# Redistribution of the later modulation rows over the steps, with a dynamic split between the two pools, deferred folding of finished row sums, and last-head attention hooks moved one unit later

A Trainium2 kernel in Tile, reviewed for correctness before it was run.

## The reference

~~~python
import jax
import jax.numpy as jnp
from jax import lax
import numpy as np
D_MODEL = 2048
BATCH = 1
SEQ = 512
DEPTH = 2
N_MIXERS = 2
N_RET_LAYERS = (DEPTH + 1) // 2
N_MLA_LAYERS = DEPTH // 2
EPS = 1e-6
ROPE_BASE = 10000.0
BLOCK = 128
RET_HEADS = 8
RET_DK = D_MODEL // RET_HEADS
RET_DV = 2 * RET_DK
RET_WIDTH = RET_HEADS * RET_DV
RET_QK = RET_HEADS * RET_DK
RET_IN = 2 * RET_QK + 2 * RET_WIDTH
MLA_HEADS = 16
MLA_NOPE = 128
MLA_ROPE = 64
MLA_V = 128
MLA_Q_RANK = 512
MLA_KV_RANK = 512
MLA_WIDTH = MLA_HEADS * MLA_V
MLA_IN = MLA_Q_RANK + MLA_KV_RANK + MLA_ROPE + MLA_WIDTH
kernel_name = "hybrid_retention_mla_adaln"
def rmsnorm(x, g):
    xf = x.astype(jnp.float32)
    y = xf * lax.rsqrt(jnp.mean(xf * xf, axis=-1, keepdims=True) + EPS)
    return (y * g.astype(jnp.float32)).astype(x.dtype)
def rope(x, pos):
    d = x.shape[-1]
    inv_freq = ROPE_BASE ** (-jnp.arange(0, d, 2, dtype=jnp.float32) / d)
    ang = pos.astype(jnp.float32)[:, :, None, None] * inv_freq
    cos = jnp.cos(ang).astype(x.dtype)
    sin = jnp.sin(ang).astype(x.dtype)
    x1, x2 = x[..., : d // 2], x[..., d // 2:]
    return jnp.concatenate([x1 * cos - x2 * sin, x2 * cos + x1 * sin], axis=-1)
def chunkwise_retention(q, k, v):
    B, S, H, _ = q.shape
    nc = S // BLOCK
    log_gamma = jnp.log1p(-jnp.exp2(-5.0 - jnp.arange(H, dtype=jnp.float32)))
    idx = jnp.arange(BLOCK, dtype=jnp.float32)
    diff = idx[:, None] - idx[None, :]
    d_intra = jnp.where(diff >= 0, jnp.exp(log_gamma[:, None, None] * jnp.maximum(diff, 0.0)), 0.0)
    xi = jnp.exp(log_gamma[:, None] * (idx + 1.0))[None, :, :, None]
    zeta = jnp.exp(log_gamma[:, None] * (BLOCK - 1.0 - idx))[None, :, :, None]
    chunk_decay = jnp.exp(log_gamma * BLOCK)[None, :, None, None]
    def to_chunks(t):
        return t.astype(jnp.float32).reshape(B, nc, BLOCK, H, t.shape[-1]).transpose(1, 0, 3, 2, 4)
    def step(state, inp):
        qi, ki, vi = inp
        scores = jnp.einsum('bhnd,bhmd->bhnm', qi, ki) * d_intra
        inner = jnp.einsum('bhnm,bhmv->bhnv', scores, vi)
        cross = jnp.einsum('bhnd,bhdv->bhnv', qi, state) * xi
        state = state * chunk_decay + jnp.einsum('bhmd,bhmv->bhdv', ki, vi * zeta)
        return state, inner + cross
    state0 = jnp.zeros((B, H, q.shape[-1], v.shape[-1]), jnp.float32)
    _, out = lax.scan(step, state0, (to_chunks(q), to_chunks(k), to_chunks(v)))
    return out.transpose(1, 0, 3, 2, 4).reshape(B, S, H, v.shape[-1])
def retention_branch(h, pos, w_in, gn_g, w_out):
    B, S, _ = h.shape
    proj = h @ w_in
    q, k, v, g = jnp.split(proj, [RET_QK, 2 * RET_QK, 2 * RET_QK + RET_WIDTH], axis=-1)
    q = rope(q.reshape(B, S, RET_HEADS, RET_DK), pos)
    k = rope(k.reshape(B, S, RET_HEADS, RET_DK), pos) * (RET_DK ** -0.5)
    v = v.reshape(B, S, RET_HEADS, RET_DV)
    y = chunkwise_retention(q, k, v)
    mu = jnp.mean(y, axis=-1, keepdims=True)
    var = jnp.mean(jnp.square(y - mu), axis=-1, keepdims=True)
    y = (y - mu) * lax.rsqrt(var + EPS)
    y = (y.reshape(B, S, RET_WIDTH) * gn_g.astype(jnp.float32)).astype(h.dtype)
    return (jax.nn.silu(g) * y) @ w_out
def causal_block_attention(q, k, v):
    B, S, H, dq = q.shape
    nb = S // BLOCK
    scale = dq ** -0.5
    qb = q.reshape(B, nb, BLOCK, H, dq).transpose(1, 0, 3, 2, 4)
    kt = k.transpose(0, 2, 1, 3)
    vt = v.transpose(0, 2, 1, 3)
    key_pos = jnp.arange(S)
    def one_block(args):
        i, qi = args
        s = jnp.einsum('bhqd,bhkd->bhqk', qi, kt).astype(jnp.float32) * scale
        qpos = i * BLOCK + jnp.arange(BLOCK)
        s = jnp.where(key_pos[None, :] <= qpos[:, None], s, -1e30)
        p = jax.nn.softmax(s, axis=-1).astype(vt.dtype)
        return jnp.einsum('bhqk,bhkd->bhqd', p, vt)
    o = lax.map(one_block, (jnp.arange(nb), qb))
    return o.transpose(1, 0, 3, 2, 4).reshape(B, S, H, v.shape[-1])
def mla_branch(h, pos, w_in, q_norm_g, w_uq, kv_norm_g, w_ukv, w_out):
    B, S, _ = h.shape
    proj = h @ w_in
    cq, ckv, k_rope, g = jnp.split(
        proj, [MLA_Q_RANK, MLA_Q_RANK + MLA_KV_RANK, MLA_Q_RANK + MLA_KV_RANK + MLA_ROPE], axis=-1)
    q = (rmsnorm(cq, q_norm_g) @ w_uq).reshape(B, S, MLA_HEADS, MLA_NOPE + MLA_ROPE)
    q = jnp.concatenate([q[..., :MLA_NOPE], rope(q[..., MLA_NOPE:], pos)], axis=-1)
    kv = (rmsnorm(ckv, kv_norm_g) @ w_ukv).reshape(B, S, MLA_HEADS, MLA_NOPE + MLA_V)
    k_nope, v = kv[..., :MLA_NOPE], kv[..., MLA_NOPE:]
    k_rope = rope(k_rope[:, :, None, :], pos)
    k = jnp.concatenate([k_nope, jnp.broadcast_to(k_rope, (B, S, MLA_HEADS, MLA_ROPE))], axis=-1)
    o = causal_block_attention(q, k, v).reshape(B, S, MLA_WIDTH)
    return (jax.nn.silu(g) * o) @ w_out
def setup_inputs(seed: int = 0) -> dict:
    key = jax.random.key(seed)
    ks = jax.random.split(key, 18)
    def w(k, shape, fan_in, gain=1.0):
        return jax.random.normal(k, shape, jnp.float32) * (gain * fan_in ** -0.5)
    def gain(k, shape):
        return 1.0 + 0.05 * jax.random.normal(k, shape, jnp.float32)
    x = jax.random.normal(ks[0], (BATCH, SEQ, D_MODEL), jnp.float32)
    c = jax.random.normal(ks[1], (BATCH, D_MODEL), jnp.float32)
    start = jax.random.randint(ks[2], (BATCH, 1), 0, 1024, dtype=jnp.int32)
    positions = start + jnp.arange(SEQ, dtype=jnp.int32)[None, :]
    return {
        "x": x,
        "c": c,
        "positions": positions,
        "ada_w": w(ks[3], (DEPTH, D_MODEL, 3 * D_MODEL), D_MODEL, 0.5),
        "ada_b": 0.01 * jax.random.normal(ks[4], (DEPTH, 3 * D_MODEL), jnp.float32),
        "norm_g": gain(ks[5], (DEPTH, D_MODEL)),
        "ret_w_in": w(ks[6], (N_RET_LAYERS, D_MODEL, RET_IN), D_MODEL),
        "ret_gn_g": gain(ks[7], (N_RET_LAYERS, RET_WIDTH)),
        "ret_w_out": w(ks[8], (N_RET_LAYERS, RET_WIDTH, D_MODEL), RET_WIDTH),
        "mla_w_in": w(ks[9], (N_MLA_LAYERS, D_MODEL, MLA_IN), D_MODEL),
        "mla_q_norm_g": gain(ks[10], (N_MLA_LAYERS, MLA_Q_RANK)),
        "mla_w_uq": w(ks[11], (N_MLA_LAYERS, MLA_Q_RANK, MLA_HEADS * (MLA_NOPE + MLA_ROPE)), MLA_Q_RANK),
        "mla_kv_norm_g": gain(ks[12], (N_MLA_LAYERS, MLA_KV_RANK)),
        "mla_w_ukv": w(ks[13], (N_MLA_LAYERS, MLA_KV_RANK, MLA_HEADS * (MLA_NOPE + MLA_V)), MLA_KV_RANK),
        "mla_w_out": w(ks[14], (N_MLA_LAYERS, MLA_WIDTH, D_MODEL), MLA_WIDTH),
        "final_norm_g": gain(ks[15], (D_MODEL,)),
    }
def reference(x, c, positions, ada_w, ada_b, norm_g, ret_w_in, ret_gn_g, ret_w_out,
              mla_w_in, mla_q_norm_g, mla_w_uq, mla_kv_norm_g, mla_w_ukv, mla_w_out,
              final_norm_g):
    c_act = jax.nn.silu(c)
    for i in range(DEPTH):
        mod = (c_act @ ada_w[i] + ada_b[i])[:, None, :]
        shift, scale, gate = jnp.split(mod, 3, axis=-1)
        h = rmsnorm(x, norm_g[i]) * (1.0 + scale) + shift
        j = i // N_MIXERS
        if i % N_MIXERS == 0:
            y = retention_branch(h, positions, ret_w_in[j], ret_gn_g[j], ret_w_out[j])
        else:
            y = mla_branch(h, positions, mla_w_in[j], mla_q_norm_g[j], mla_w_uq[j],
                           mla_kv_norm_g[j], mla_w_ukv[j], mla_w_out[j])
        x = x + gate * y
    return rmsnorm(x, final_norm_g)
_drawn_inputs = setup_inputs
def setup_inputs(seed=0):
    import zlib
    import numpy as np
    out = dict(_drawn_inputs(seed))
    spreads = {}
    factors = {'ada_b': 5.757,
     'norm_g': 2.897,
     'ret_gn_g': 5.685,
     'mla_q_norm_g': 8.0,
     'mla_kv_norm_g': 8.0}
    for name, (base, spread) in spreads.items():
        noise = np.random.default_rng([zlib.crc32(name.encode()), seed]).standard_normal(out[name].shape)
        drawn = base * np.exp(spread * noise) if base else spread * noise
        out[name] = jnp.asarray(drawn.astype(out[name].dtype))
    for name, factor in factors.items():
        out[name] = (out[name] * factor).astype(out[name].dtype)
    return out
~~~

## The kernel before

This version passed the check below.

Parts that the change does not touch are left out, as marked.

~~~python
import math
from contextlib import ExitStack, contextmanager
import concourse.bass as bass
import concourse.tile as tile
from concourse import mybir
from concourse.masks import make_causal_mask, make_identity
from concourse._compat import with_exitstack
F32 = mybir.dt.float32
F32R = mybir.dt.float32r
I32 = mybir.dt.int32
AF = mybir.ActivationFunctionType
ALU = mybir.AluOpType
AX = mybir.AxisListType
P = 128
T = 512
NT = T // P
D = 2048
KD = D // P
EPS = 1e-6
RH = 8
MH = 16
def rope_frequencies(d):
# ... lines 23 to 25 left out
def shape_constants():
# ... lines 27 to 29 left out
    rot[:, 1] = np.tile(rope_frequencies(64), 4)
    rot[:, 2] = np.tile(np.repeat(np.array([-1.0, 1.0], np.float32), 32), 2)
# ... lines 32 to 62 left out
):
    nc = tc.nc
    PE, ACT, DVE, POOL = nc.tensor, nc.scalar, nc.vector, nc.gpsimd
# ... lines 66 to 68 left out
    base = ctx.enter_context(tc.tile_pool(name="base", bufs=1))
    psum = ctx.enter_context(tc.tile_pool(name="psum", bufs=4, space=bass.MemoryType.PSUM))
    dram = ctx.enter_context(tc.tile_pool(name="dram", bufs=1, space=bass.MemoryType.DRAM))
    qk_d = dram.tile([RH * T, T], F32, name="qk_d")
    v_d = dram.tile([RH * T, T], F32, name="v_d")
    g_d = dram.tile([RH * T, T], F32, name="g_d")
    x1_d = dram.tile([D, T], F32, name="x1_d")
    sg2_d = dram.tile([D, T], F32, name="sg2_d")
    o2_d = dram.tile([D, T], F32, name="o2_d")
    c_d = dram.tile([1, D], F32, name="c_d")
    def big(name, dt=F32R):
        return base.tile([P, 2, T], dt, tag="big", bufs=16, name=name)
    def k4(name, dt=F32R):
        return base.tile([P, 2, T], dt, tag="k4", bufs=8, name=name)
    def k4b(name, dt=F32R):
        return base.tile([P, 2, T], dt, tag="k4b", bufs=4, name=name)
    def tmp(name, shape=(P, T)):
        return base.tile(list(shape), F32, tag="tmp", bufs=6, name=name)
    def acc(name):
        return psum.tile([P, T], F32, tag="acc", bufs=4, name=name)
    def aux(name):
        return psum.tile([P, T], F32, tag="aux", bufs=4, name=name)
    def small(name, n=1):
        return base.tile([P, n], F32, tag="small", bufs=24, name=name)
    ident = base.tile([P, P], F32, name="ident")
    make_identity(nc, ident)
    mask = base.tile([P, P], F32, name="mask")
    make_causal_mask(nc, mask, mask_val=-1e30)
    ones = base.tile([P, P], F32, name="ones")
    DVE.memset(ones, 1.0)
    few = base.tile([P, 2 * NT], F32, name="few")
# ... lines 100 to 110 left out
    def load_w(parts, a, b, name, later=None, where=None, halved=False):
        raw = base.tile([P, a, b], F32, tag="raw", bufs=3, name=f"{name}_raw")
# ... lines 113 to 119 left out
        return hi, lo
    def rows(w, u, n, c0, cn):
        return w[u * n * P : (u + 1) * n * P, c0 : c0 + cn].rearrange("(k p) n -> p k n", p=P)
    def whole(raw):
        return raw
    def mm3(o, lhs, rhs, first, last, seeded=False):
        PE.matmul(o, lhs[0], rhs[0], start=first and not seeded, stop=False, skip_group_check=seeded)
        PE.matmul(o, lhs[0], rhs[1], start=False, stop=False, skip_group_check=seeded)
        return PE.matmul(o, lhs[1], rhs[0], start=False, stop=last, skip_group_check=seeded)
    def chunk(units, banks, lhs, rhs, evac, tail=1, order=None, seeded=False):
        nu, nb = len(units), len(banks)
        order = order or range(nb)
        def emit(w, kts, ki, b, first, last):
            mm3(banks[b], lhs(w, ki, kts[ki], b), rhs(w, ki, kts[ki], b), first, last, seeded)
        for ui, (load, kts) in enumerate(units[: nu - tail]):
# ... lines 135 to 164 left out
    vcol = base.tile([P, P + 56], F32, name="vcol")
# ... lines 166 to 172 left out
    EVEN, ASIDE = 16, 0
    def pair_tile(pool, tag, name):
        return pool.tile([P, 2 * 1024 + EVEN], F32R, tag=tag, bufs=1, name=name)
    a_col, b_col, gate_c, ready, n_pairs = [], [], [], {}, [0]
    for i in range(3):
        ready[i] = pair_tile(base, f"pair{i}", f"pair_{i}")
        if i < 2:
            for cols, name in ((a_col, "a_col"), (b_col, "b_col"), (gate_c, "gate_c")):
                cols.append(base.tile([P, KD], F32, name=f"{name}{i}"))
# ... lines 182 to 189 left out
    def two_tiles(where, shape, name, at=EVEN):
        if where is None:
            return parts_of(next_pair(name), shape, at)
        return [base.tile(list(shape), F32R, tag=t, bufs=n, name=f"{name}_{i}") for i, (t, n) in enumerate(where)]
# ... lines 194 to 209 left out
    def rot(pool, name):
        return pool.tile([P, T], F32, tag="rot", bufs=2, name=name)
    def rotary_tables(cos, sin, col, signed, name, queue):
        pos_i = base.tile([P, T], I32, tag="tmp", bufs=6, name=f"{name}_pi")
# ... lines 214 to 251 left out
    l0 = tc.tile_pool(name="l0", bufs=1)
# ... lines 253 to 260 left out
    NU = KD // 2
# ... lines 262 to 269 left out
    def first_load(kind, u):
        cn = 512
        where = (("k4b", 4), ("k4b", 4)) if kind == "g" else None
        raw = big(f"{kind}0_{u}_raw", F32) if u == 0 else base.tile(
# ... lines 274 to 284 left out
    def load_mod(kt, s):
        aw = l0p.tile([P, D], F32, tag="aw", bufs=4, name=f"aw_{kt}_{s}")
# ... lines 287 to 324 left out
    def swap(old, new):
        if old is not None:
            partial[old] = []
            for b, ps in enumerate(banks[old]):
                keep = l0p.tile([P, T], F32, tag="part", bufs=5, name=f"part_{old}_{len(loaded)}_{b}")
# ... lines 330 to 352 left out
    A_, V_, T_, S_ = (getattr(mybir.EngineType, e) for e in ("Activation", "DVE", "PE", "SP"))
# ... lines 354 to 364 left out
    H = T // 2
    def sums_tile(n, more):
        shape = [P, 2, 2, H]
        if n < 8:
            return base.tile(shape, F32R, tag="k4", bufs=8, name=f"sums_{n}")
        if n < 12:
            return base.tile(shape, F32R, tag="k4b", bufs=4, name=f"sums_{n}")
        return more(shape, f"sums_{n}")
    def form_sums(u, acts, sums, staged, more, late=False, apart=False):
# ... lines 374 to 380 left out
        DVE.tensor_sub(f[1][:, 1, :], o[:, :H], f[0][:, 1, :])
        def part():
            for i in range(2):
                s = sums[2 * u + i] = sums_tile(u + 8 * i if apart else 2 * u + i, more)
# ... lines 385 to 388 left out
    def staged0(name):
        f = base.tile([P, 4, H], F32, tag="k4b", bufs=4, name=name)
# ... lines 391 to 408 left out
    c_all = l0p.tile([P, D], F32, name="c_all")
# ... lines 410 to 417 left out
    bias1 = l0p.tile([P, KD], F32, name="bias1")
# ... lines 419 to 430 left out
    def diagonal(t):
        diags.append(l0p.tile([P, P], F32, tag="diag", bufs=4, name=f"x_diag{t}"))
        DVE.tensor_scalar(out=diags[t], in0=ident, scalar1=norm[t], scalar2=None, op0=ALU.mult)
    tables_d = dram.tile([4 * P, T], F32, name="tables_d")
# ... lines 435 to 551 left out
    for u in range(1, NU):
# ... lines 553 to 572 left out
        else:
            first_raw = base.tile([P, 2, T], F32, tag="raw", bufs=3, name="qk1_0_r")
# ... lines 575 to 599 left out
    lp = tc.tile_pool(name="lp", bufs=1)
    lpp = lp.__enter__()
    own_ready = [pair_tile(lpp, "own", "own_pair")]
    def keep_rows(ps, dst_d, r0, name, func=AF.Identity, own=None):
        st = lpp.tile([P, T], F32, tag="st", bufs=2, name=name) if own is None else own(name)
# ... lines 605 to 614 left out
    class Step:
        def __init__(self, load=None, prepare=None, multiply=None, follow=None, rows=0, sums=None):
            self.units = [(load, prepare)] if load else []
            self.multiply, self.follow = multiply, follow or (lambda: None)
            self.rows, self.sums = rows, sums
            self.beside = {"load": [], "early": [], "form": [], "multiply": []}
    def plain_steps(nu, kn, parts, cn, name, take, n, lhs, rhs, evac, seeded=False, halved=0, **kw):
        banks = {}
        def step(u):
            w = {}
            def load():
                w["raw"] = base.tile([P, kn, cn], F32, tag="raw", bufs=3, name=f"{name}_{u}_r")
# ... lines 627 to 652 left out
    def turns(raw_tags, own):
        n = [0, 0]
        def raw_tile(shape, name):
            n[0] += 1
            pool, tag, bufs = raw_tags[n[0] % len(raw_tags)]
            return pool().tile(shape, F32, tag=tag, bufs=bufs, name=f"{name}_r")
# ... lines 659 to 661 left out
        return raw_tile, part_tiles
    def seven_steps(h, block, form, raw_tile, part_tiles, finish, rows):
        at = EVEN
        x_, s_, y_, z_, m1, m4, m5 = ([None] * 2 for _ in range(7))
# ... lines 666 to 675 left out
        def step(second, u):
# ... lines 677 to 728 left out
            def follow():
# ... lines 730 to 738 left out
                if second and u == KD // 2 - 1:
                    finish(x_, s_, y_, m4, m5)
            return Step(load, prepare, multiply, follow, rows=rows(second, u))
        return [step(second, u) for second in (False, True) for u in range(KD // 2)]
    def seven_rows_steps(name, load_half, acts, sums, raw_tile, part_tiles, finish, rows, level=((False, 0),)):
        x_, s_, y_, z_, m1, m4, m5 = ([] for _ in range(7))
        def moving(n, p):
# ... lines 746 to 766 left out
        def step(second, u):
            n = f"{name}_{int(second)}{u}"
            w = {}
            ats = (EVEN if (second, u) in level else ASIDE, ASIDE)
            def load():
                w["o"] = w["e"] = None
                for key, odd_ in (("o", 1), ("e", 0)) if second else (("e", 0), ("o", 1)):
                    js = (1,) if second and key == "e" else (0, 1)
                    w[key] = raw_tile([P, 2, T] if len(js) == 2 else [P, T], f"{n}{key}")
                    v = w[key] if len(js) == 2 else w[key].rearrange("p (i n) -> p i n", i=2)
                    for c, j in enumerate(js):
                        nc.sync.dma_start(v[:, :, c * H : (c + 1) * H], load_half(u, odd_, j))
# ... lines 779 to 818 left out
            def follow():
# ... lines 820 to 826 left out
                if second and u == NU7 - 1:
                    finish(x_[0], s_[0], y_[0], m4[0], m5[0])
            return Step(load, prepare, multiply, follow, rows=rows(second, u))
        NU7 = KD // 4
        return [step(second, u) for second in (False, True) for u in range(NU7)]
    def heads_steps(h):
        wvg = w_ret_in[:, 4096:12288].rearrange("k (j n) -> k j n", j=2)
        def finish(x_, s_, y_, m4, m5):
            for b in range(2):
                keep_rows(x_[b], v_d, h * T + b * P, f"v{h}_st{b}")
            for b in range(2):
                keep_rows(s_[b], g_d, h * T + b * P, f"g{h}_st{b}", AF.Silu, tmp)
            for b in range(2):
                r0 = h * T + (2 + b) * P
                DVE.tensor_add(m4[b], m4[b], y_[b])
                POOL.dma_start(v_d[r0 : r0 + P, :], m4[b])
                DVE.tensor_add(m5[b], m5[b], y_[b])
                ACT.activation(m5[b], m5[b], AF.Silu)
                POOL.dma_start(g_d[r0 : r0 + P, :], m5[b])
        return seven_steps(
            h, lambda kt, j: wvg[kt * P : (kt + 1) * P, j, h * T : (h + 1) * T],
            lambda n, u, b: form(hT, sums1, n, u, b), *turns1, finish,
            lambda second, u: int(second and (u % 2 == 1 or (h > 1 and u in (2, 4)))),
        )
    sums2 = {}
    turns1 = turns(
        ((lambda: lpp, "own_r", 3), (lambda: base, "raw", 3)),
        lambda name: own_ready.pop() if own_ready else pair_tile(lpp, "own", name),
    )
    def staged1(name):
        f = lpp.tile([P, 4, H], F32, tag="own_r", bufs=3, name=name)
        return f[:, 0:2, :], f[:, 2:4, :]
    def more1(shape, name):
        return lpp.tile(shape, F32R, tag="sums", bufs=4, name=name)
    def qk_parts_of(h):
        return lambda u: qk_parts(h, u)
    def in_turn(i):
        return None if i % 2 else tmp
    def qk_steps(h):
# ... lines 866 to 868 left out
        def finish(x, s, y, m4, m5):
            def store(j, half, t):
                r0 = (4 * h + 2 * j) * P
                POOL.dma_start(
                    qk_d[r0 : r0 + 2 * P, half * H : (half + 1) * H].rearrange("(b p) n -> p b n", p=P),
                    t.rearrange("p (b n) -> p b n", b=2),
                )
            for j, ps in enumerate((x, s)):
                st = lpp.tile([P, T], F32, tag="st", bufs=2, name=f"qk{h}_st{j}")
# ... lines 878 to 882 left out
        return seven_rows_steps(
            f"qk{h}", load_half, hT, sums1, *turns1, finish, lambda second, u: int(second and u < 2),
        )
    steps = []
    for h in range(1, RH):
        if h == 1:
            steps += plain_steps(
                8, 2, qk_parts_of(h), 512, f"qk{h}", aux, 4,
                lambda w, ki, kt, b: w_block(w, ki, b), lambda w, ki, kt, b: act_row(hT[kt]),
                lambda b, ps: keep_rows(ps, qk_d, (4 + b) * P, f"qk1_st{b}", own=in_turn(b)),
                sums=lambda u: {0: 2, 1: 3, 2: 4, 4: 5, 5: 6, 6: 7}.get(u),
            )
        elif h < 6:
            steps += qk_steps(h)
        steps += heads_steps(h)
    def later_modulation(pieces, silu_c, pool, buffers):
        n = 0
        for i, sect, part in pieces:
            name = f"mod_{i}_{sect}_{part}"
            mc = base.tile([P, 2, 8], F32, tag="mod_c", bufs=2, name=f"{name}_c")
            for b in range(8):
                for j in range(2):
                    tag, bufs = buffers[n % len(buffers)]
                    n += 1
                    aw = pool.tile([P, 2, T], F32, tag=tag, bufs=bufs, name=f"{name}_{b}{j}")
                    r0 = sect * D + (8 * part + b) * P
                    nc.sync.dma_start(
                        aw, ada_t[i, r0 : r0 + P, j * 1024 : (j + 1) * 1024].rearrange("p (a n) -> p a n", a=2)
                    )
                    def add(aw=aw, j=j, b=b, mc=mc, what=(i, sect, part)):
                        DVE.scalar_tensor_tensor(
                            out=aw, in0=aw, scalar=1.0, in1=silu_c[j], op0=ALU.mult, op1=ALU.mult,
                            accum_out=mc[:, j, b : b + 1],
                        )
                        if b == 7 and j == 1:
                            use_modulation(*what, mc)
                    yield add
    def use_modulation(i, sect, part, mc):
        both = small(f"mod_{i}_{sect}_{part}_s", 8)
        DVE.tensor_add(both, mc[:, 0, :], mc[:, 1, :])
        if sect == 2:
            cols = slice(part * 8, part * 8 + 8)
            DVE.tensor_add(gate_c[i][:, cols], both, gate_bias[i][:, cols])
        else:
            modulate(i, both if sect == 0 else None, both if sect == 1 else None, part * 8, 8)
    def load_c(pool, tag, bufs):
        halves_ = [pool.tile([P, 2, T], F32, tag=tag, bufs=bufs, name=f"c_{tag}{j}") for j in range(2)]
        for j, half in enumerate(halves_):
            nc.sync.dma_start(
                half.rearrange("p a n -> p (a n)"),
                c_d[0:1, j * 1024 : (j + 1) * 1024].rearrange("o n -> (o n)").partition_broadcast(P),
            )
# ... lines 935 to 938 left out
    def token_factors(ps, n0, n, name):
        r = rsqrt(ps[:, n0 : n0 + n], n, 1.0 / D, name)
        diag = tmp(f"{name}_diag")
        for t in range(n):
            DVE.tensor_scalar(
                out=diag[:, t * P : (t + 1) * P], in0=ident, scalar1=r[:, t : t + 1], scalar2=None, op0=ALU.mult
            )
        return diag
# ... lines 947 to 950 left out
    def l1_tile(tag, bufs, name, shape=(P, T), dt=F32):
        return pools["l1"].tile(list(shape), dt, tag=tag, bufs=bufs, name=name)
    def odd(name):
        n_odd[0] += 1
        return l1_tile("odd1" if n_odd[0] > 2 else "odd0", 2, name, (P, 2, T), F32R)
    n_odd = [0]
    rotary, o1_in = [], {}
# ... lines 958 to 964 left out
    def retention(h, own, own2=None):
        raws, sg, qk, v, s_hl, aside, ys, yn = {}, [], [], [], [], {}, [], []
        def fetch(key, tag, src_d, r0):
            raws[key] = l1_tile(tag, 4, f"{key}_{h}_r")
            nc.sync.dma_start(raws[key], src_d[r0 : r0 + P, :])
        def load_qk(n):
            for j in range(2):
# ... lines 972 to 982 left out
        def rope(n, j):
            dst = (own2 or own)(f"qk_{h}_{n}_{j}p")
            rope_half(raws[f"qk{n}0"], raws[f"qk{n}1"], j == 1, dst, f"rope_{h}_{n}_{j}")
            qk.append(dst)
# ... lines 987 to 1019 left out
        def group_norm():
# ... lines 1021 to 1029 left out
            DVE.scalar_tensor_tensor(
                out=nmr, in0=stats.rearrange("p (i s) -> p i s", s=2)[:, :, 0], scalar=-1.0, in1=r,
                op0=ALU.mult, op1=ALU.mult,
            )
            for i in range(NT):
# ... lines 1035 to 1048 left out
        def form_input():
            for j, ps in enumerate(aside["yT"]):
# ... lines 1051 to 1055 left out
                if h == 0:
                    f = tmp(f"y2_{h}_{j}")
                    DVE.scalar_tensor_tensor(out=f, in0=ps, scalar=gn, in1=sg[j], op0=ALU.mult, op1=ALU.mult)
                    ACT.copy(hj, f)
                    DVE.tensor_sub(lj, f, hj.bitcast(F32))
                else:
                    ACT.activation(hj, ps, AF.Identity, scale=gn)
                    DVE.scalar_tensor_tensor(
                        out=lj, in0=ps, scalar=gn, in1=hj.bitcast(F32), op0=ALU.mult, op1=ALU.subtract
                    )
        return [
# ... lines 1067 to 1080 left out
        ]
    def place(pieces, block, first):
        for i, piece in enumerate(pieces):
            for kind, fn in piece.items():
                block[first + i].beside[kind].append(fn)
    def light(block, which):
        for i in which:
            block[i].rows += 1
    block = []
    for h in (6, 7):
        block += plain_steps(
            8, 2, qk_parts_of(h), 512, f"qk{h}", acc, 4,
            lambda w, ki, kt, b: w_block(w, ki, b), lambda w, ki, kt, b: act_row(hT[kt]),
            lambda b, ps, h=h: keep_rows(
                ps, qk_d, (4 * h + b) * P, f"qk{h}_st{b}",
                own=tmp,
            ),
        )
    n_p = len(steps)
    steps += block
    heads = [retention(0, k4), retention(1, k4, odd)]
    x1 = []
    NU1 = 4
    def x1_block(b, r):
        if not x1:
            x1.extend(k4(f"x1_{j}", F32) for j in range(KD // 2))
        kt = 4 * r + b
        return x1[kt // 2][:, kt % 2, :]
    o1_banks = {}
    def seed(n, r, t):
        o1_banks[n, r, t] = (aux if n == 3 and r in (1, 2) else acc)(f"o1_{n}_{r}_{t}")
        if n > 0:
            ACT.copy(o1_banks[n, r, t], x1_block(t, r))
    def keep_sums(n, r, t):
        ACT.copy(x1_block(t, r), o1_banks[n, r, t])
# ... lines 1116 to 1120 left out
    def x1_out(r, b, half=None):
# ... lines 1122 to 1125 left out
        DVE.scalar_tensor_tensor(
            out=v, in0=o1_banks[3, r, b][:, cols], scalar=gate_c[0][:, kt : kt + 1], in1=o1_res[b, r][:, cols],
            op0=ALU.mult, op1=ALU.add,
        )
        if half != 0:
# ... lines 1131 to 1138 left out
    def o1_unit(n, r, u, kn, cn, where=None):
        w = []
        def load():
            w.append(base.tile([P, kn, cn], F32, tag="raw", bufs=3, name=f"o1_{n}_{r}_{u}_r"))
            nc.sync.dma_start(w[0], rows(w_ret_out[2 * n * T : 2 * (n + 1) * T], u, kn, r * T, cn))
        def prepare():
            hl = two_tiles(where, [P, kn, cn], f"o1_{n}_{r}_{u}_p", ASIDE if kn == 1 and u > 3 else EVEN)
            split(w[0], *hl)
            w[:] = hl
        return w, (load, prepare)
    def o1_product(n, w, kt, ki, b, r, c0=0, cols=slice(0, T), last=False):
        a = [p[:, kt % 2, cols] for p in o1_in[n, kt // 2]]
        o = o1_banks[n, r, b][:, cols]
        first = n == 0 and kt == 0
        for i, j in ((0, 0), (0, 1), (1, 0)):
            PE.matmul(
                o, w[i][:, ki, c0 + b * P : c0 + (b + 1) * P], a[j], start=first and i + j == 0, stop=last and i == 1,
                skip_group_check=True,
            )
    def round_steps(n, r, done):
        res = []
        for u in range(NU1):
# ... lines 1161 to 1163 left out
            def multiply(u=u, w=w):
# ... lines 1165 to 1167 left out
                for ki, t in order:
                    if (n, r, t) not in o1_banks:
                        seed(n, r, t)
                    o1_product(n, w, 2 * u + ki, ki, t, r, last=u == NU1 - 1 and ki == 1)
            def follow(u=u):
                if u == NU1 - 1:
# ... lines 1174 to 1177 left out
        return res
    def go_on(n, r, after):
        def done(t):
            if after is None:
                o1_banks[n + 1, r, t] = o1_banks[n, r, t]
                return
            keep_sums(n, r, t)
            seed(n, after, t)
        return done
    for n in range(3):
        block = []
        cols = range(4) if n % 2 == 0 else range(3, -1, -1)
        for r, after in zip(cols, [*cols[1:], None]):
            block += round_steps(n, r, go_on(n, r, after))
        heads += [retention(2 * n + 2 + i, big) for i in range(2)]
        light(block, (0, 2, 3, 4, 6, 7, 10, 11, 12, 14, 15, 0, 3, 7, 11, 15))
        steps += block
    def outs(r, blocks, half=None):
        late = None
        for b in blocks:
            add = x1_out(r, b, half)
            if late is not None:
                late()
            late = add
        late()
    block = round_steps(3, 3, lambda b: None) + round_steps(3, 2, lambda b: None)
    block[3].follow = lambda: outs(3, range(4))
    def second_out():
        outs(2, range(4))
        for b in range(4):
            seed(3, 1, b)
    block[7].follow = second_out
    wide = [
        o1_unit(
# ... lines 1212 to 1217 left out
    for u in range(4):
# ... lines 1219 to 1221 left out
        step.multiply = lambda u=u: [o1_product(3, wide[u][0], u, 0, b, r, r * T) for r, b in order]
        block.append(step)
    def tail_block(r, b, half):
        for u in range(4, 8):
# ... lines 1226 to 1237 left out
    def h2_pair(u, half):
        cols = slice(half * H, (half + 1) * H)
        sides = []
        for kt in (2 * u, 2 * u + 1):
            t = tmp(f"h2f_{half}_{kt}")[:, :H]
            DVE.scalar_tensor_tensor(
                out=t, in0=x1[u][:, kt % 2, cols], scalar=a_col[1][:, kt : kt + 1], in1=norm2["r", half][:, cols],
                op0=ALU.mult, op1=ALU.mult,
            )
            if h2[kt] is None:
# ... lines 1248 to 1251 left out
        def lows():
            for kt, t, hi, lo in sides:
                DVE.scalar_tensor_tensor(
                    out=lo, in0=t, scalar=b_col[1][:, kt : kt + 1], in1=hi.bitcast(F32), op0=ALU.add, op1=ALU.subtract
                )
        return lows
    def h2_pairs(*which):
        late = None
        for u, half in which:
            lows = h2_pair(u, half)
            if late is not None:
# ... lines 1263 to 1266 left out
    def out_behind(r, b, half):
        late_sums.append(x1_out(r, b, half))
        if len(late_sums) > 1:
            late_sums.pop(0)()
    def tail0():
        for b in range(4):
# ... lines 1273 to 1290 left out
    def tail3():
# ... lines 1292 to 1300 left out
        queued(out_behind, 0, 3, 1)
        queued(late_sums.pop(0))
    for i, (multiply, follow) in enumerate(
        (
# ... lines 1305 to 1307 left out
    ):
        step = Step(multiply=multiply, follow=follow)
        step.units = [wide[u][1] for u in (6, 7)] if i == 0 else []
        block.append(step)
    def write_whole(b):
        some = o1_in[3, 0][0]
        o1_banks[3, 2, b] = aux(f"o1_3_2_{b}")
        PE.matmul(o1_banks[3, 2, b], some[:, 0, 0:P], some[:, 0, :], start=True, stop=True)
    for b in range(4):
        block[2].beside["multiply"].append(lambda b=b: write_whole(b))
        block[3].beside["form"].append(lambda b=b: ACT.copy(o1_banks[3, 2, b], x1_block(b, 2)))
        block[5].beside["form"].append(lambda b=b: seed(3, 0, b))
        block[0].beside["load"].append(lambda b=b: load_residual(3, b, "vr"))
        block[2].beside["load"].append(lambda b=b: load_residual(2, b, "ld"))
        block[5].beside["load"].append(lambda b=b: load_residual(0, b, "vr"))
        block[9].beside["load"].append(lambda b=b: load_residual(1, b, "ld"))
    steps += block
    for h, pieces in enumerate(heads):
        place(pieces, steps, n_p + 16 * (h // 2) + 4 * (h % 2))
    mla_tables = []
    def next_tables():
# ... lines 1329 to 1342 left out
    def l2_tile(tag, bufs, name, shape=(P, T), dt=F32):
        return pools["l2"].tile(list(shape), dt, tag=tag, bufs=bufs, name=name)
# ... lines 1345 to 1369 left out
    def kr_load():
        kr["raw"] = base.tile([P, KD, 64], F32, tag="raw", bufs=3, name="kr_raw")
        nc.sync.dma_start(kr["raw"], w_mla_in[:, 1024:1088].rearrange("(k p) n -> p k n", p=P))
    def kr_prepare():
        kr["w"] = [base.tile([P, 8, 2, 64], F32R, tag="k4b", bufs=4, name=f"kr_w{i}") for i in range(2)]
# ... lines 1375 to 1440 left out
    qn_s = base.tile([P, 16], F32, name="qn_s")[:, :NT]
# ... lines 1442 to 1511 left out
    NPR = MH // 2
# ... lines 1513 to 1537 left out
    def unit_load(kind, pr, u):
        cn = 384 if kind == "uq" else 512
        raw = unit_raw[kind, pr, u] = base.tile([P, 2, cn], F32, tag="raw", bufs=3, name=f"{kind}_{pr}_{u}_r")
# ... lines 1541 to 1607 left out
    def part_values(pr, j):
        v = base.tile([P, 2, 2, 256], F32R, tag="big", bufs=16, name=f"v2_{pr}_{j}")
        heads2[pr]["v", j] = v
        return parted(heads2[pr]["uv", j].rearrange("p (t n) -> p t n", t=2), v[:, :, 0, :], v[:, :, 1, :])
    def attend(h):
# ... lines 1613 to 1622 left out
        def exps(i):
# ... lines 1624 to 1633 left out
            DVE.tensor_reduce(out=nb[i], in_=ps[i][:, :n], axis=AX.X, op=ALU.max, negate=True)
            ACT.activation(p_[i][:, :n], ps[i][:, :n], AF.Exp, bias=nb[i], accum_out=side["sm"][:, i : i + 1])
        def reciprocals():
            side["rs"] = small(f"rs_{h}", NT)
            DVE.reciprocal(side["rs"], side["sm"])
        def normalise():
            for i in range(NT):
# ... lines 1641 to 1643 left out
                else:
                    DVE.tensor_scalar(out=v, in0=v, scalar1=r, scalar2=None, op0=ALU.mult)
        place = [(0, 0), (1, 0), (2, 0), (1, 384)]
        def transposes():
# ... lines 1648 to 1675 left out
    gate_sums = [base.tile([P, 2, 8], F32, tag="mod_c", bufs=2, name=f"gate_sums{i}") for i in range(2)]
    def gate_load(part, n):
        j, b = n // 8, n % 8
        if b == 0:
            half = gate_c_half[j] = big(f"c_gate{part}{j}", F32)
            nc.sync.dma_start(
                half.rearrange("p a n -> p (a n)"),
                c_d[0:1, j * 1024 : (j + 1) * 1024].rearrange("o n -> (o n)").partition_broadcast(P),
            )
        aw = l2_tile("bw", 2, f"mod_gate_{part}{b}{j}", (P, 2, T))
        r0 = 2 * D + (8 * part + b) * P
        nc.sync.dma_start(aw, ada_t[1, r0 : r0 + P, j * 1024 : (j + 1) * 1024].rearrange("p (a n) -> p a n", a=2))
        return aw, part, j, b, gate_c_half[j]
    def gate_sum(aw, part, j, b, c_half):
        DVE.scalar_tensor_tensor(
            out=aw, in0=aw, scalar=1.0, in1=c_half, op0=ALU.mult, op1=ALU.mult,
            accum_out=gate_sums[part][:, j, b : b + 1],
        )
        if (j, b) == (1, 7):
            use_modulation(1, 2, part, gate_sums[part])
    def attention_step(pr):
        nx = pr + 1
# ... lines 1698 to 1758 left out
            queued(gate_sum, *sums[j])
            queued(queued(part_values, nx, j))
        if here:
            queued(va1)
            queued(re1)
    def krope_parts():
        krope.append(big("kr"))
        split(kr["f"], krope[0][:, 0, :], krope[0][:, 1, :])
    first = Step(multiply=lambda: (queued(krope_parts), attention_step(-1)))
    first.units = [unit("ukv", 0, 0)]
    steps[-1].units += [unit("uq", 0, u) for u in range(2)]
    steps.append(first)
    for pr in range(NPR - 1):
        steps.append(Step(multiply=lambda pr=pr: attention_step(pr)))
    def all_rows():
        pieces = [(0, 2, 0), (0, 2, 1), (1, 0, 0)]
        yield from later_modulation(pieces, load_c(lpp, "bm", 2), lpp, [("bw", 2)])
        while "l1" not in pools:
            yield None
        l1p = pools["l1"]
        pieces = [(1, 0, 1), (1, 1, 0), (1, 1, 1)]
        yield from later_modulation(pieces, load_c(l1p, "odd1", 2), l1p, [("odd0", 2)])
    later = all_rows()
    steps[0].w["hl"], steps[0].units = first_hl, []
    loads = [load for step in steps for load, _ in step.units]
    fetched = []
    def prepare_for(i):
        units = steps[i].units if i < len(steps) else ()
        with behind(V_, A_):
            for _, prepare in units:
                prepare()
        return len(units)
    with behind(S_):
        for load in loads[:2]:
            load()
    n_loaded, n_prepared = 2, 0
    queued(sum_parts.pop(0))
    for b in range(4):
        queued(keep_rows, v0[b], v_d, b * P, f"v0_st{b}", AF.Identity, in_turn(b))
    for i, step in enumerate(steps):
        if i == n_p:
            lp.__exit__(None, None, None)
            l1 = tc.tile_pool(name="l1", bufs=1)
            pools["l1"] = l1.__enter__()
            l1_tile("gap", 1, "gap", (P, EVEN))
        if i == n_l2:
            l1.__exit__(None, None, None)
            l2 = tc.tile_pool(name="l2", bufs=1)
            pools["l2"] = l2.__enter__()
            l2_ready.append(pair_tile(pools["l2"], "own", "own_pair2"))
        with behind(S_):
            while n_loaded < min(n_prepared + 3, len(loads)):
                loads[n_loaded]()
                n_loaded += 1
            if i in (n_p, n_l2):
                pool, tables, n0 = (pools["l1"], rotary, 0) if i == n_p else (pools["l2"], rotary2, 2)
                for n, name in enumerate(("cos", "sin")):
                    tables.append(rot(pool, f"{name}_{n0}"))
                    nc.sync.dma_start(tables[n], tables_d[(n0 + n) * P : (n0 + n + 1) * P, :])
            for load in step.beside["load"]:
# ... lines 1819 to 1823 left out
        with behind(V_, A_):
            while sum_parts:
                sum_parts.pop(0)()
        with behind(V_, A_):
            for form_ in step.beside["form"]:
# ... lines 1829 to 1834 left out
        with behind(V_, A_):
            ahead = 2 if i < n_p - 2 else 1
            for j, add in list(fetched):
                if j + ahead <= i:
                    add()
                    fetched.remove((j, add))
            if step.sums is not None:
                sum_parts.append(form_sums(step.sums, hT, sums1, staged1, more1, True))
        if i + 1 < len(steps):
            for _ in range(steps[i + 1].rows):
                with behind(S_):
                    fetched += [(i, f) for f in (next(later, None),) if f is not None]
        with behind(V_, A_, T_):
            step.follow()
    for add in [add for _, add in fetched] + list(later):
        add()
    l2p = pools["l2"]
    last = [attend(2 * NPR - 2 + s) for s in range(2)]
    def scored(pieces):
        scores, exps, normalise = pieces[:3]
        pieces[5]()
        for i in range(NT):
            scores(i)
            exps(i)
        normalise()
    def transposed(pieces):
        pieces[3]()
        for j in range(3):
            pieces[4](j)()
    def valued(pieces):
        pieces[6]()
        pieces[7]()
    scored(last[0])
    l2_hooks = {
        0: lambda: scored(last[1]), 1: lambda: transposed(last[0]),
        2: lambda: (valued(last[0]), transposed(last[1])), 3: lambda: valued(last[1]),
    }
    x2 = [k4(f"x2_{j}", F32) for j in range(KD // 2)]
    ss2 = l2p.tile([P, T], F32, tag="o2", bufs=2, name="x2_ss")
    o2_in, o2_res = {}, {}
    gate_pending, gate_n = [], [0, 0]
    def o2_hooks(i):
        l2_hooks.get(i, lambda: None)()
        with behind(V_):
            while gate_pending:
                gate_sum(*gate_pending.pop())
        with behind(S_):
            for _ in range(min(1, 16 - gate_n[0]) if 4 < i and i > gate_n[1] else 0):
                gate_pending.insert(0, gate_load(1, gate_n[0]))
                gate_n[0] += 1
        gate_n[1] = i
# ... lines 1886 to 1894 left out
    def o2_unit(r, u, kn, cn, where=None):
        halved = kn == 1 and u >= KD - 4
        wt = load_w([(whole, rows(w_mla_out, u, kn, r * T, cn))], kn, cn, f"o2_w{r}_{u}", where=where, halved=halved)
        k = r, u * kn // 2
        if k not in o2_split:
# ... lines 1900 to 1903 left out
    def o2_out(kt, ps, half=None):
        cols = slice(0, T) if half is None else slice(half * H, (half + 1) * H)
        if kt not in o2_res:
            tag, bufs = ("sg", 3) if kt >= 13 else ("pp", 5)
            o2_res[kt] = l2p.tile([P, T], F32, tag=tag, bufs=bufs, name=f"o2_xr{kt}")
            nc.sync.dma_start(o2_res[kt], x1_d[kt * P : (kt + 1) * P, :])
        v = x2[kt // 2][:, kt % 2, cols]
        DVE.scalar_tensor_tensor(
            out=v, in0=ps[:, cols], scalar=gate_c[1][:, kt : kt + 1], in1=o2_res[kt][:, cols],
            op0=ALU.mult, op1=ALU.add,
        )
        sq = ss2 if kt == 0 else tmp(f"x2_sq{kt}_{half}")[:, cols]
        ACT.activation(sq, v, AF.Square)
        ACT.activation(v, v, AF.Identity, scale=final_c[:, kt : kt + 1])
        def add():
            if kt > 0:
                DVE.tensor_add(ss2[:, cols], ss2[:, cols], sq)
        add.squares = sq
        return add
    for r in range(2):
        run(
# ... lines 1925 to 1952 left out
    def out_end(b, half):
        late2.append(queued(o2_out, 8 + b, banks2[b], half))
        if len(late2) > 1:
            queued(late2.pop(0))
    def factor_sums(half, more=None):
        for i, ss in enumerate((ss2,) if more is None else (ss2[:, half * H :], more)):
            for t in range(2):
                o = (2 * half + t if more is None else t) * P
                PE.matmul(
                    sums2_[:, 2 * half + t : 2 * half + t + 1], ss[:, o : o + P], crow, start=i + t == 0,
                    stop=i == 1 or more is None, skip_group_check=True,
                )
    def factor_root(half):
        norm2["f", half] = rsqrt(sums2_[:, 2 * half : 2 * half + 2], 2, 1.0 / D, f"x2_{half}")
    def factor_diagonals(half):
        diag = norm2["fd"] = tmp(f"x2_{half}_diag")
        for t in range(2):
            DVE.tensor_scalar(
                out=diag[:, t * P : (t + 1) * P], in0=ident, scalar1=norm2["f", half][:, t : t + 1], scalar2=None,
                op0=ALU.mult,
            )
    def factor_spread(half):
        spread(factor2, norm2["fd"], 2 * half, 2)
    def final(half, j, engine=DVE, factor=None):
        cols = slice(half * H, (half + 1) * H)
        y = base.tile([P, 2, H], F32, tag="big", bufs=16, name=f"y_{half}_{j}")
# ... lines 1979 to 1987 left out
    for b in range(8):
# ... lines 1989 to 1999 left out
        if b in (0, 7):
            queued(late2.pop(0))
        out_end(b, 1)
        if b == 2:
# ... lines 2004 to 2016 left out
    def scaled(n):
        t, q, ps = turned[n]
        y = base.tile([P, 2, H], F32, tag="big", bufs=16, name=f"y_1_{t}_{q}").rearrange("p a n -> p (a n)")
# ... lines 2020 to 2043 left out
_INS = [
# ... lines 2045 to 2047 left out
def kernel(**inputs):
# ... lines 2049 to 2066 left out
    for name, a in named:
        arrays[name] = a
        args.append(nc.dram_tensor(name, a.shape, _mybir.dt.from_np(a.dtype), kind="ExternalInput").ap())
    args.append(nc.dram_tensor("out_0_dram", (2, KD // 2, P, 2, T // 2), _mybir.dt.float32, kind="ExternalOutput").ap())
# ... lines 2071 to 2077 left out
~~~

## The change

The 96 row products that give the later modulation (gate of layer 0, shift and scale of layer 1) are spread more evenly. The value/gate head steps carry fewer, and the last steps of the query/key block and the third output round carry more. The split between the `lpp` and `l1` pools follows from the step row counts instead of falling on a piece boundary. The short vector work that turns a finished piece's sums into modulation columns is put behind the next row's product, so that it does not wait on an accumulator just written. The closing attention work of the last two heads also starts one output unit later.

~~~diff
--- before.py
+++ after.py
@@ -845,9 +845,9 @@
                 POOL.dma_start(g_d[r0 : r0 + P, :], m5[b])
         return seven_steps(
             h, lambda kt, j: wvg[kt * P : (kt + 1) * P, j, h * T : (h + 1) * T],
             lambda n, u, b: form(hT, sums1, n, u, b), *turns1, finish,
-            lambda second, u: int(second and (u % 2 == 1 or (h > 1 and u in (2, 4)))),
+            lambda second, u: int(second and (u % 2 == 1 or (h > 5 and u in (2, 4)))),
         )
     sums2 = {}
     turns1 = turns(
         ((lambda: lpp, "own_r", 3), (lambda: base, "raw", 3)),
@@ -894,30 +894,35 @@
             )
         elif h < 6:
             steps += qk_steps(h)
         steps += heads_steps(h)
-    def later_modulation(pieces, silu_c, pool, buffers):
-        n = 0
-        for i, sect, part in pieces:
+    row_pieces = [(0, 2, 0), (0, 2, 1), (1, 0, 0), (1, 0, 1), (1, 1, 0), (1, 1, 1)]
+    later_rows = [(piece, b, j) for piece in row_pieces for b in range(8) for j in range(2)]
+    row_sums, ended = {}, []
+    def later_modulation(which, silu_c, pool, tag):
+        for piece, b, j in which:
+            i, sect, part = piece
             name = f"mod_{i}_{sect}_{part}"
-            mc = base.tile([P, 2, 8], F32, tag="mod_c", bufs=2, name=f"{name}_c")
-            for b in range(8):
-                for j in range(2):
-                    tag, bufs = buffers[n % len(buffers)]
-                    n += 1
-                    aw = pool.tile([P, 2, T], F32, tag=tag, bufs=bufs, name=f"{name}_{b}{j}")
-                    r0 = sect * D + (8 * part + b) * P
-                    nc.sync.dma_start(
-                        aw, ada_t[i, r0 : r0 + P, j * 1024 : (j + 1) * 1024].rearrange("p (a n) -> p a n", a=2)
-                    )
-                    def add(aw=aw, j=j, b=b, mc=mc, what=(i, sect, part)):
-                        DVE.scalar_tensor_tensor(
-                            out=aw, in0=aw, scalar=1.0, in1=silu_c[j], op0=ALU.mult, op1=ALU.mult,
-                            accum_out=mc[:, j, b : b + 1],
-                        )
-                        if b == 7 and j == 1:
-                            use_modulation(*what, mc)
-                    yield add
+            if b == j == 0:
+                row_sums[piece] = base.tile([P, 2, 8], F32, tag="mod_c", bufs=2, name=f"{name}_c")
+            aw = pool.tile([P, 2, T], F32, tag=tag, bufs=2, name=f"{name}_{b}{j}")
+            r0 = sect * D + (8 * part + b) * P
+            nc.sync.dma_start(
+                aw, ada_t[i, r0 : r0 + P, j * 1024 : (j + 1) * 1024].rearrange("p (a n) -> p a n", a=2)
+            )
+            def add(aw=aw, j=j, b=b, piece=piece):
+                DVE.scalar_tensor_tensor(
+                    out=aw, in0=aw, scalar=1.0, in1=silu_c[j], op0=ALU.mult, op1=ALU.mult,
+                    accum_out=row_sums[piece][:, j, b : b + 1],
+                )
+                use_ended()
+                if b == 7 and j == 1:
+                    ended.append(piece)
+            yield add
+    def use_ended():
+        while ended:
+            piece = ended.pop()
+            use_modulation(*piece, row_sums[piece])
     def use_modulation(i, sect, part, mc):
         both = small(f"mod_{i}_{sect}_{part}_s", 8)
         DVE.tensor_add(both, mc[:, 0, :], mc[:, 1, :])
         if sect == 2:
@@ -1096,8 +1101,9 @@
                 own=tmp,
             ),
         )
     n_p = len(steps)
+    light(block, (13, 14, 14, 15, 15))
     steps += block
     heads = [retention(0, k4), retention(1, k4, odd)]
     x1 = []
     NU1 = 4
@@ -1189,9 +1195,9 @@
         cols = range(4) if n % 2 == 0 else range(3, -1, -1)
         for r, after in zip(cols, [*cols[1:], None]):
             block += round_steps(n, r, go_on(n, r, after))
         heads += [retention(2 * n + 2 + i, big) for i in range(2)]
-        light(block, (0, 2, 3, 4, 6, 7, 10, 11, 12, 14, 15, 0, 3, 7, 11, 15))
+        light(block, (0, 2, 3, 4, 6, 7, 10, 11, 12, 14, 15, 0, 3, 7, 11, 15) + ((1, 8, 13) if n == 2 else ()))
         steps += block
     def outs(r, blocks, half=None):
         late = None
         for b in blocks:
@@ -1770,15 +1776,15 @@
     steps.append(first)
     for pr in range(NPR - 1):
         steps.append(Step(multiply=lambda pr=pr: attention_step(pr)))
     def all_rows():
-        pieces = [(0, 2, 0), (0, 2, 1), (1, 0, 0)]
-        yield from later_modulation(pieces, load_c(lpp, "bm", 2), lpp, [("bw", 2)])
+        yield from later_modulation(later_rows[:n_first_rows], load_c(lpp, "bm", 2), lpp, "bw")
         while "l1" not in pools:
             yield None
         l1p = pools["l1"]
-        pieces = [(1, 0, 1), (1, 1, 0), (1, 1, 1)]
-        yield from later_modulation(pieces, load_c(l1p, "odd1", 2), l1p, [("odd0", 2)])
+        yield from later_modulation(later_rows[n_first_rows:], load_c(l1p, "odd1", 2), l1p, "odd0")
+    n_first_rows = sum(step.rows for step in steps[: n_p + 1])
+    assert sum(step.rows for step in steps) == len(later_rows), (n_first_rows, sum(step.rows for step in steps))
     later = all_rows()
     steps[0].w["hl"], steps[0].units = first_hl, []
     loads = [load for step in steps for load, _ in step.units]
     fetched = []
@@ -1847,8 +1853,9 @@
         with behind(V_, A_, T_):
             step.follow()
     for add in [add for _, add in fetched] + list(later):
         add()
+    use_ended()
     l2p = pools["l2"]
     last = [attend(2 * NPR - 2 + s) for s in range(2)]
     def scored(pieces):
         scores, exps, normalise = pieces[:3]
@@ -1865,10 +1872,10 @@
         pieces[6]()
         pieces[7]()
     scored(last[0])
     l2_hooks = {
-        0: lambda: scored(last[1]), 1: lambda: transposed(last[0]),
-        2: lambda: (valued(last[0]), transposed(last[1])), 3: lambda: valued(last[1]),
+        1: lambda: scored(last[1]), 2: lambda: transposed(last[0]),
+        3: lambda: (valued(last[0]), transposed(last[1])), 4: lambda: valued(last[1]),
     }
     x2 = [k4(f"x2_{j}", F32) for j in range(KD // 2)]
     ss2 = l2p.tile([P, T], F32, tag="o2", bufs=2, name="x2_ss")
     o2_in, o2_res = {}, {}
~~~

## The check

The check is the build for the chip, then a run in the instruction-level simulator with its race detector on. The run must end, and the outputs must be finite and agree with the reference within bounds. The ways it can end:

A. it passes
B. a data race: two accesses to the same memory (SBUF, PSUM or DRAM) that nothing orders, a PSUM bank conflict among them
C. a semaphore race: a wait that different increments can meet, or an increment or clear that is not ordered with a wait and can change what the wait sees
D. deadlock or hang: instructions wait on each other for ever, whether the build finds the cycle, the simulator stops, or the run times out
E. NaN or inf turns up in an output or on the way
F. wrong values: finite, but they differ from the reference by more than the check allows
G. a read of memory that was never written or still holds another tile's data, or an access out of bounds
H. the build refuses the kernel: no space, an operand or instruction that the hardware rules do not allow, or a check of the builder such as low-precision accumulation
I. the chip stops the program with an error

## The review, before the run

**Row counts.** `qk_steps` for h = 2..5 gives 2 rows each, so 8. `heads_steps` gives 4 for each of 7 heads, plus 2 each for h = 6 and 7, so 32. That is 40 before `n_p`. The new `light(block, (13, 14, 14, 15, 15))` adds 5. The three rounds add 16 + 16 + 19 = 51. The sum is 96 = `len(later_rows)`, so the assert holds on the code shown. `steps[0].rows` is 0, so no row is lost by fetching only for `steps[i + 1]`.

**Pool split.** `steps[n_p].rows` is 0, so `n_first_rows` is 40. The last `lpp` row belongs to step n_p-1. It is fetched at i = n_p-2 and added at i = n_p-1 (`ahead` is 1 there), before `lp.__exit__`. Piece (1,0,0) is split after b = 3. Its `row_sums` tile is in `base`, and both copies of c hold the same values. Safe.

**Row buffers.** "bw" sees at most one fetch per step with `ahead` 2, and the add precedes the fetch, so two slots suffice. "odd0" sees at most two per step with `ahead` 1, also two slots.

**Earlier use of "odd0"/"odd1".** The first `l1` row is now fetched at i = n_p+12. Head 1's four `odd` tiles belong to pieces that start at n_p+4. The query/key tiles should be finished by the scores, before that. A late reader would delay the DMA; a deadlock would need a loop through the sync queue. Small risk.

**"mod_c", two slots.** A finished piece stays live across the next piece's first product and is then read by `use_ended()`, so two slots are enough between pieces. `gate_sums[0]` can take the slot of (1,1,0). `gate_sums[1]` is written by the part-1 loads in `o2_hooks`, after the loop. No cycle seen.

**Last-head hooks.** `valued(last[1])` moves from unit 3 to unit 4. The last heads' rows should be needed only by the last output units. Some doubt remains because the prefetch code is not shown.

**Least trusted place: the deferred use of the last piece.** `add` calls `use_ended()` first and only then does `if b == 7 and j == 1: ended.append(piece)`. A piece is therefore folded by the next row's `add`.

The first five pieces have such a successor. Piece (1,1,1) does not: row 96 is the last row. It is fetched for step 15 of the n = 2 block and added one step later. After that `next(later, None)` has nothing more to give, so no `add` runs in the rest of the loop. The only other call is the bare `use_ended()` after `for i, step in enumerate(steps)` has ended.

That piece is layer 1, section 1, part 1. `use_modulation` sends it to `modulate(i, None, both, 8, 8)`, which supplies the scale behind `a_col[1]` columns 8 to 15. `h2_pair` reads those columns with `scalar=a_col[1][:, kt : kt + 1]`. The `h2_pair` calls belong to the n = 3 block and the projection before attention, all of it inside the step loop. `attention_step` runs in that same loop and needs the result.

In program order the read comes before the only write of those columns. Tile derives dependencies from that order, so it makes the late write wait for the reads. It does not make the reads wait for the write. The old code called `use_modulation` inside the same `add`, well before the tail.

`a_col[1]` is its own tile in `base`, and columns 0 to 7 are written by piece (1,1,0). It therefore has a slot and the build should accept the read. Columns 8 to 15 have never been written, so the simulator holds NaN there. By the Trainium skill's "VectorE: DVE Perf Modes", a [P, 1] scalar is read per partition, so every token of h2 rows kt = 8..15 becomes NaN. The layer-1 projections contract over all 16 kt, so everything after them is NaN. If `a_col[1]` were prefilled in code not shown, the values would be finite but wrong.

Shift pieces (1,0,0) and (1,0,1), scale piece (1,1,0) and both gate pieces of layer 0 are folded in time.

The root cause is a read of unwritten columns. The likely first report is the NaN it produces.

Chances: A 3%, B 1%, C 1%, D 4%, E 53%, F 6%, G 29%, H 3%, I 0%.

Forecast: E.

## The result

The version read memory that it had not written, or went out of bounds.

~~~text
RuntimeError: Attempt to read data for sbuf tensor a_col1_91 (id: 16) accessed memory that's uninitialized
~~~

## The repair

A later version passed the same check. Against the failing version:

~~~diff
--- before.py
+++ after.py
@@ -1834,18 +1834,20 @@
             for form_ in step.beside["form"]:
                 form_()
         with behind(T_):
             step.multiply()
         with behind(T_):
             for multiply in step.beside["multiply"]:
                 multiply()
         with behind(V_, A_):
             ahead = 2 if i < n_p - 2 else 1
+            if all(j + ahead > i for j, _ in fetched):
+                use_ended()
             for j, add in list(fetched):
                 if j + ahead <= i:
                     add()
                     fetched.remove((j, add))
             if step.sums is not None:
                 sum_parts.append(form_sums(step.sums, hT, sums1, staged1, more1, True))
         if i + 1 < len(steps):
             for _ in range(steps[i + 1].rows):
                 with behind(S_):
~~~

## Why

**What the change deferred.** In the version before, the last product of a piece called `use_modulation(*what, mc)` in the same `add`. The change splits that in two. `add` now issues its product, calls `use_ended()`, and only then runs `if b == 7 and j == 1:` and `ended.append(piece)`. A finished piece is therefore folded only when a later `add` runs, or at the single bare `use_ended()` placed after the step loop.

**Which piece has no later add.** `later_rows` ends with piece (1, 1, 1) at b = 7, j = 1. The row counts total 40 + 5 + 51 = 96, so no row remains after it.

The query/key block takes steps n_p to n_p+15 and the three rounds take n_p+16 to n_p+63. The last step with rows is step 15 of the n = 2 block, n_p+63, which has two: `light` lists 15 twice. They are fetched at i = n_p+62, and `ahead` is 1 there, so both are added at i = n_p+63. The first of these adds finds `ended` empty. So does the second, which then appends (1, 1, 1).

From n_p+64 on, `steps[i + 1].rows` is 0 and `fetched` is empty. No `add` runs again inside the loop.

**The read before the write.** `use_modulation` passes this piece on as `modulate(i, both if sect == 0 else None, both if sect == 1 else None, part * 8, 8)`, which is the scale for columns 8 to 15 of layer 1. `h2_pair` reads `scalar=a_col[1][:, kt : kt + 1]` for every kt it handles, as part of the closing work of the n = 3 block and of the projection before attention. That work is in the loop, before the bare `use_ended()` after it.

Tile takes its dependencies from the order in which the code issues accesses. The late write is made to follow the reads, and nothing makes the reads wait for it. The first such read of a column from 8 on finds bytes that nothing has written. The simulator stops with "Attempt to read data for sbuf tensor a_col1_91 (id: 16) accessed memory that's uninitialized". `a_col1` is the name given by `name=f"{name}{i}"` to the layer-1 tile.

The other five pieces each have a following row whose `add` folds them in time.

**The repair.** It adds two lines before the loop over `fetched`: `if all(j + ahead > i for j, _ in fetched):` and `use_ended()`. When no add is due in a step, any piece already ended is folded there. When an add is due, that add folds it as before.

At i = n_p+64 `fetched` is empty, `all` over nothing is true, and (1, 1, 1) is folded. That is the first step of the n = 3 block. Its eight whole-round steps and four wide-unit steps all come before the steps with the tail functions. The write now precedes the reads in code order, and Tile orders the reads after it.

This cures the fault. The missing columns are computed and used, nothing is prefilled to quiet the checker, and the later version passed.

The moved row counts, the split at `n_first_rows`, the `assert` and the shifted `l2_hooks` stand unchanged in the passing version. They are not the cause.

**What stays open.** The message gives neither the column nor the reading instruction. The body of `modulate` and the calls of `h2_pairs` are in lines left out, so the write to `a_col[1]` and the exact first reader are inferred from names and structure.

## On a chip

The fault would do harm on a chip too: the scale columns for the upper half of layer 1 would be whatever those SBUF bytes held before, so h2 and everything after it would be wrong unless those bytes happened to hold the right values, with nothing in the code to stop it. This rests on the order of read and write in the code; no page or run shown says what unwritten SBUF holds on the chip.

## The review in hindsight

The review named the cause but chose another letter. The deciding step was asking, for the piece that is folded by "the next row's `add`", which piece has no next row: "Piece (1,1,1) does not: row 96 is the last row." It then followed that piece to `a_col[1]` columns 8 to 15 and to their reader in `h2_pair`. The tool message names that tile.

The step that went wrong is "The likely first report is the NaN it produces." It assumed the simulator would let the read through and object only to its value. The review had already written "Columns 8 to 15 have never been written" and "a read of unwritten columns", which is case G in its own words. The read comes before any NaN can appear in h2, so a check on reads reports first. No line of the kernel was missing for this; the choice between E and G was about which check speaks first, and G received 29%.

## What to carry to other kernels

When a change moves a finishing action from the item that completes it to the next item, ask what runs it for the last item. A flush after the loop is enough only if no reader of the result sits inside the loop, so find the first reader and compare its place in the code with the flush. Tile orders accesses as the code issues them, so a write issued after its reader leaves that reader with unwritten or older bytes. In this simulator the read of unwritten bytes was reported as uninitialised memory, not as a NaN further on.
